# A change to a kernel

A Trainium2 kernel in raw Bass. Each change is traced through the code before it is run; then its result is given, and at the end why.

## The inputs

From the reference program:

~~~python
D_MODEL = 2048
BATCH = 1
SEQ = 256
DEPTH = 1
CTX_LEN = 256
GRID_W = 64
HEAD_DIM = 128
DA_HEADS = 8
DA_HALF = HEAD_DIM // 2
MLA_HEADS = 8
MLA_NOPE = 128
MLA_ROPE = 64
MLA_V = 128
Q_RANK = 384
KV_RANK = 256
ROPE_DIM = 64
ROPE_BASE = 10000.0
D_FF = 5632
CONV_W = 3
N_MOD = 6
EPS = 1e-6
Q_BLOCK = 128
DA_WIDTH = DA_HEADS * HEAD_DIM
MLA_WIDTH = MLA_HEADS * MLA_V
MIX_WIDTH = DA_WIDTH + MLA_WIDTH
MLA_QK = MLA_NOPE + MLA_ROPE
IN_WIDTH = 3 * DA_WIDTH + Q_RANK + KV_RANK + MLA_ROPE
DA_SCALE = 1.0 / math.sqrt(DA_HALF)
MLA_SCALE = 1.0 / math.sqrt(MLA_QK)
DEPTH_2 = 2
DN_QK_HEADS = 8
DN_V_HEADS = 16
DN_DK = 128
DN_DV = 128
DN_CONV = 4
DN_CHUNK = 64
SW_HEADS = 8
SW_PATTERNS = ((128, 1), (512, 4), (2048, 16))
SW_GROUPS = 3
SW_BLOCK = 128
ROPE_THETA = 500000.0
ROPE_DIM_2 = HEAD_DIM // 4
SC_WIDTH = 3072
SC_CONV = 3
A_Q = DN_QK_HEADS * DN_DK
A_K = DN_QK_HEADS * DN_DK
A_V = DN_V_HEADS * DN_DV
A_Z = A_V
B_Q = SW_GROUPS * SW_HEADS * HEAD_DIM
B_Z = B_V
def setup_inputs(seed=0):
    out = dict(first_inputs(seed))
    for name, value in second_inputs(seed + 1).items():
        if name != "x":
            out[name + "_2"] = value
    return out
def setup_inputs(seed=0):
    import zlib
    import numpy as np
    out = dict(_drawn_inputs(seed))
    spreads = {}
    factors = {'norm1_w': 4.827,
     'q_norm_w': 8.0,
     'kv_norm_w': 8.0,
     'lambda_q1': 4.41,
     'lambda_q2': 64.0,
     'lambda_k2': 3.883,
     'subln_w': 3.724,
     'conv_b': 8.0,
     'norm2_w': 4.902}
    for name, (base, spread) in spreads.items():
        noise = np.random.default_rng([zlib.crc32(name.encode()), seed]).standard_normal(out[name].shape)
        drawn = base * np.exp(spread * noise) if base else spread * noise
        out[name] = __import__('jax').numpy.asarray(drawn.astype(out[name].dtype))
    for name, factor in factors.items():
        out[name] = (out[name] * factor).astype(out[name].dtype)
    return out
~~~

## The kernel

This version passes the check below. Parts that the changes do not touch are left out, as marked.

~~~python
import math
from contextlib import ExitStack
import numpy as np
import concourse.bass as bass
from concourse import mybir
F32 = mybir.dt.float32
F32R = mybir.dt.float32r
ALU = mybir.AluOpType
ACT = mybir.ActivationFunctionType
AX = mybir.AxisListType.X
P = 128
SEQ = 256
TILES = SEQ // P
D = 2048
KT = D // P
CHUNK = 512
CT = CHUNK // P
GROUP = 4
RING = 4
# ... lines 20 to 61 left out
N_PROJ = 40
# ... lines 63 to 67 left out
class Count:
    def __init__(self, engine, sem):
        self.engine, self.sem, self.n, self.loop_at = engine, sem, 0, None
    def begin(self, i, first, per_turn):
        self.loop_at = (i, first, per_turn, self.n)
    def end(self, last):
# ... lines 74 to 86 left out
    def __init__(self, w, chunks, groups, pieces, accs, k0=0, both=False):
        self.w, self.chunks, self.groups, self.k0, self.both = w, chunks, groups, k0, both
        self.p0, self.c0 = pieces, accs
        self.per = len(groups)
        self.p1 = pieces + chunks * self.per
        self.c1 = accs + chunks * (2 if both else 1)
def at(v, i, step):
    return v if i is None else v + i * step
def build_program(nc, A, out):
    with ExitStack() as ctx:
        sems = {}
        def sem(name):
            if name not in sems:
                sems[name] = ctx.enter_context(nc.semaphore(name))
            return sems[name]
# ... lines 102 to 104 left out
        def place(name, shape, dt=F32, at=None):
            size = (int(np.prod(shape[1:])) * 4 + 31) // 32 * 32
            off = top[0] if at is None else at
            if at is None:
                top[0] += size
            assert off % 32 == 0 and off + size <= base + SBUF_BYTES, (name, off + size - base - SBUF_BYTES)
            return nc.alloc_sbuf_tensor_at(name, shape, dt, offset=off)
        def region(start, end):
            pos = [start]
            def put(name, shape, dt=F32):
                t = place(name, shape, dt, at=pos[0])
                pos[0] += (int(np.prod(shape[1:])) * 4 + 31) // 32 * 32
                assert pos[0] <= end, (name, pos[0] - end)
                return t
            return put
        raw = [place(f"raw{s}", [P, GROUP, CHUNK]) for s in range(RING)]
# ... lines 121 to 128 stand in the diff
        X0 = top[0]
        X = place("X", [P, TILES, D])
        S0 = top[0]
        stg = [place(f"stg{i}", [P, TILES, CHUNK]) for i in range(2)]
        tmp = place("tmp", [P, 2, CHUNK])
        S1 = top[0]
        ident = place("ident_sb", [P, P])
        NCOL = 311 + 16 + 64 + 16 * 3 + 5
        col = place("col", [P, NCOL])
        stat = place("stat", [P, 32])
# ... lines 139 to 141 left out
        condf = place("condf", [P, KT, 2])
        sel2 = place("sel2", [P, 2])
        sel4 = place("sel4", [P, CT, CT])
        ps = ctx.enter_context(nc.psum_tensor("ps", [P, 8, CHUNK], F32))
# ... lines 146 to 151 left out
        m1 = col[:, pos:pos + 2 * KT].rearrange("p (k j) -> p k j", j=2)
        sh1 = col[:, pos + 2 * KT:pos + 4 * KT].rearrange("p (k j) -> p k j", j=2)
        pos += 4 * KT
# ... lines 155 to 157 left out
        C["eps"] = col[:, pos:pos + 1]
        C["zero"] = col[:, pos + 1:pos + 2]
        C["lam"] = col[:, pos + 2:pos + 3]
        sub02 = col[:, pos + 3:pos + 4]
        C["eps2"] = col[:, pos + 4:pos + 5]
        layers = {}
        pieces, accs = N_PROJ, 0
        def layer(name, w, chunks, n_k, n_groups, k0=0, both=False):
            nonlocal pieces, accs
            layers[name] = Layer(w, chunks, k_groups(n_k, n_groups), pieces, accs, k0, both)
# ... lines 168 to 175 stand in the diff
            layer(name, hyb, chunks, KT, 4)
        layer("hout", A["hyb_w_out_2"][0], 4, 24, 8)
        layer("scin", A["sc_w_in_2"][0], 4 * SC_W // CHUNK, KT, 4)
        layer("scout", A["sc_w_out_2"][0], 4, SC_KT, 8)
        def dram(name, shape):
            return nc.dram_tensor(name, shape, F32, kind="Internal").ap()
        MOD = dram("mod_rows", (2, ADA_COLS, CHUNK))
        PROJ = dram("proj", (2 * SEQ, IN_W))
        PQ = dram("proj_q", (SEQ, HEADS * (NOPE + ROPE)))
        PKV = dram("proj_kv", (2 * SEQ, HEADS * (NOPE + VD)))
# ... lines 186 to 194 left out
        def load_piece(sp, L, p, kt, n_k, c_at, ncols=CHUNK, i=None, step=0):
            s = p % RING
            if p >= N_PROJ + RING or i is not None:
                sp.wait_ge(sem("lo_done"), at(p - RING + 1, i, step))
            k = (L.k0 + kt) * P
            sp.dma_start(raw[s][:, 0:n_k, 0:ncols],
                         L.w[k:k + n_k * P, bass.ds(c_at, ncols)].rearrange("(k p) n -> p k n", p=P)
                         ).then_inc(sem(f"landed{s}"), 16)
        def load_chunk(sp, L, n, c_at, ncols=CHUNK, i=None, step=0, skip=0):
            for g, (kt, n_k) in enumerate(L.groups):
                if g >= skip:
                    load_piece(sp, L, L.p0 + n * L.per + g, kt, n_k, c_at, ncols, i, step)
        def split_hi(act, L, n, g, ncols=CHUNK, i=None, step=0):
            p, n_k = L.p0 + n * L.per + g, L.groups[g][1]
            s = p % RING
            act.wait_ge(sem(f"landed{s}"), at(16 * (p // RING + 1 - LAND0[s]), i, step * 16 // RING))
            act.wait_ge(sem("piece_used"), at(p - RING + 1, i, step))
            nc.scalar.activation(w_hi[s][:, 0:n_k, 0:ncols], raw[s][:, 0:n_k, 0:ncols], ACT.Copy
                                 ).then_inc(sem("hi_done"), 1)
        def split_lo(dve, L, n, g, ncols=CHUNK, i=None, step=0):
            p, n_k = L.p0 + n * L.per + g, L.groups[g][1]
            s = p % RING
            dve.wait_ge(sem("hi_done"), at(p + 1, i, step))
            nc.vector.tensor_tensor(w_lo[s][:, 0:n_k, 0:ncols], raw[s][:, 0:n_k, 0:ncols],
                                    w_hi[s][:, 0:n_k, 0:ncols].bitcast(F32), ALU.subtract
                                    ).then_inc(sem("lo_done"), 1)
        def split_chunk(split, eng, L, n, ncols=CHUNK, i=None, step=0, hooks={}, skip=0):
            for g in range(L.per):
                if g in hooks:
                    hooks[g]()
                if g >= skip:
                    split(eng, L, n, g, ncols, i, step)
# ... lines 227 to 233 stand in the diff
        def matmul_chunk(pe, L, n, c, acts, ncols=CHUNK, i=None, step=0, cstep=0, hooks={}, by_tile=False):
            for j in range(len(acts)):
                wait_acc_free(pe, c + j, i, cstep)
            tail = L.per - RING if by_tile else L.per
            for g, (kt0, n_k) in enumerate(L.groups[:tail]):
                if g in hooks:
                    hooks[g]()
                p = L.p0 + n * L.per + g
                s = p % RING
                pe.wait_ge(sem("lo_done"), at(p + 1, i, step))
                for k in range(n_k):
                    kt = kt0 + k
                    for j, (hi, lo) in enumerate(acts):
                        for t in range(TILES):
                            o = ps[:, acc_pair(c + j) + t, 0:ncols]
                            h, l = hi(kt, t), lo(kt, t)
                            nc.tensor.matmul(o, h, w_hi[s][:, k, 0:ncols], start=kt == 0, stop=False)
                            nc.tensor.matmul(o, h, w_lo[s][:, k, 0:ncols], start=False, stop=False)
                            last = nc.tensor.matmul(o, l, w_hi[s][:, k, 0:ncols], start=False,
                                                    stop=kt == L.groups[-1][0] + L.groups[-1][1] - 1)
                last.then_inc(sem("piece_used"), 1)
            if by_tile:
                hi, lo = acts[0]
                for t in range(TILES):
                    for g, (kt0, n_k) in enumerate(L.groups[tail:]):
                        p = L.p0 + n * L.per + tail + g
                        s = p % RING
                        pe.wait_ge(sem("lo_done"), p + 1)
                        for kt in range(kt0, kt0 + n_k):
                            o = ps[:, acc_pair(c) + t, 0:ncols]
                            h, l, k = hi(kt, t), lo(kt, t), kt - kt0
                            nc.tensor.matmul(o, h, w_hi[s][:, k, 0:ncols], start=kt == 0, stop=False)
                            nc.tensor.matmul(o, h, w_lo[s][:, k, 0:ncols], start=False, stop=False)
                            last = nc.tensor.matmul(o, l, w_hi[s][:, k, 0:ncols], start=False,
                                                    stop=kt == L.groups[-1][0] + L.groups[-1][1] - 1)
                        if t == 1:
                            last.then_inc(sem("piece_used"), 1)
                    if t == 0:
                        last.then_inc(sem("tile_done"), 1)
            if "end" in hooks:
                hooks["end"]()
# ... lines 275 to 279 left out
        def chunk_done(eng, L, n, i=None, step=0):
            eng.wait_ge(sem("piece_used"), at(L.p0 + (n + 1) * L.per, i, step))
# ... lines 282 to 316 left out
        def ada_sp(sp):
# ... lines 318 to 320 left out
            sp.dma_start(ident[:], A["const_ident"]).then_inc(sem("cols_in"), 16)
# ... lines 322 to 355 left out
        def ada_copy(dve, M):
            dve.wait_ge(sem("ada_used"), RING * (M + 1))
# ... lines 358 to 360 left out
        def ada_out(dve, chain, M):
# ... lines 362 to 367 left out
            if part == 1:
                nc.vector.tensor_tensor(scol[:], both, pair(C["b_s1"]), ALU.add).then_inc(sem("cols_out"), 1)
                dve.wait_ge(sem("cols_out"), M + 1)
                chain.done(nc.vector.scalar_tensor_tensor(m1[:, kt, :], scol[:], 1.0, pair(C["norm1_w"]), ALU.add, ALU.mult))
            else:
                nc.vector.tensor_tensor(sh1[:, kt, :], both, pair(C["b_sh1"]), ALU.add).then_inc(sem("cols_out"), 1)
# ... lines 374 to 393 left out
        def z_copy(act, j):
            act.wait_ge(sem("flip_t"), j + 1)
            nc.scalar.activation(z_tile(j).rearrange("p k s -> p (k s)"), ps[:, 7, :], ACT.Copy).then_inc(sem("z_done"), 1)
# ... lines 397 to 412 left out
        def h_high(act, j):
            act.wait_ge(sem("flip_f"), j + 1)
            nc.scalar.activation(h_split(j)[0], tmp_f(j), ACT.Copy).then_inc(sem("flip_hi"), 1)
# ... lines 416 to 524 left out
        def square_part(act, name, src, n, t, k, group=0, junk=None):
            if k >= TILES:
                act.wait_ge(sem("norm_ss"), squares_until(name, k - TILES + 1))
            c = 8 * group + 4 * t + n
            nc.scalar.activation(ps[:, 6 + t, :] if junk is None else junk, src, ACT.Square, accum_out=part[:, c:c + 1]).then_inc(sem("norm_ss"), 1)
        def x_cols(n, t):
            return X[:, t, n * CHUNK:(n + 1) * CHUNK]
        def x_squares(act, name, L, n, tiles=range(TILES)):
            c = L.c0 + n
            for t in tiles:
                if n == 3 and t == 0:
                    act.wait_ge(sem("x_part"), x_part_until(name, 1))
                else:
                    act.wait_ge(sem(f"acc_free{c % 2}"), c // 2 + 1)
                square_part(act, name, x_cols(n, t), n, t, 2 * n + t)
        def sum_parts(dve, name, s_at, squares, group=0):
            dve.wait_ge(sem("norm_ss"), squares_until(name, squares))
            nc.vector.reduce_sum(stat[:, s_at:s_at + TILES], part[:, 8 * group:8 * group + 8].rearrange("p (t n) -> p t n", t=TILES),
                                 AX).then_inc(sem("x_part"), 1)
        def root_act(act, name, k, s_at, n=TILES):
            act.wait_ge(sem("x_part"), x_part_until("n3" if name == "fn" else name, k))
# ... lines 546 to 552 left out
                                     ).then_inc(sem("norm_ss"), 1)
                act.wait_ge(sem("norm_ss"), TILES * NORMS.index(name) + t + 1)
# ... lines 555 to 559 left out
        def norm_diag_dve(dve, name, n, s_at, chain, diag=diag):
# ... lines 561 to 580 left out
        def flip_hooks(pe, L, name, src, right, first_wait, ready=None, first=0):
# ... lines 582 to 589 left out
            def pairs_for(g):
                kt, n_k = L.groups[min(g, L.per - 1)]
# ... lines 592 to 598 left out
        def flip_dve(dve, name, n_pairs, scale, shift, hi, lo, hooks={}):
# ... lines 600 to 639 left out
        def flip_act(act, name, n_pairs, hi):
            for j in range(n_pairs):
                act.wait_ge(sem("flip_f"), copies_before(name) + j + 1)
                nc.scalar.activation(hi[:, 2 * j:2 * j + 2, :], tmp_f(j), ACT.Copy).then_inc(sem("flip_hi"), 1)
# ... lines 644 to 664 left out
        GROUPS = {"in": k_groups(KT, 4), "lat_q": k_groups(KT, 4), "lat_kv": k_groups(KT, 4), "uk": [(0, KV_RANK // P)],
# ... lines 666 to 679 left out
        def piece(p):
            j, g = PIECES[p]
            kind, w, c0, ncols, both, _ = CHUNKS[j]
            kt, n_k = GROUPS[kind][g]
            return w[kt * P:(kt + n_k) * P, c0:c0 + ncols].rearrange("(k p) n -> p k n", p=P), n_k, ncols
        def proj_load(sp, p):
            src, n_k, ncols = piece(p)
            if p >= RAW_PROJ:
                sp.wait_ge(sem("lo_done"), p - RAW_PROJ + 1)
            sp.dma_start(raw[p % RAW_PROJ][:, 0:n_k, 0:ncols], src).then_inc(sem(f"landed{p % RAW_PROJ}"), 16)
# ... lines 690 to 704 left out
        def proj_sp(sp):
# ... lines 706 to 716 left out
            sp.wait_ge(sem("lo_done"), N_PROJ)
# ... lines 718 to 722 left out
        def proj_hi(act, p):
            _, n_k, ncols = piece(p)
            s = p % RING
            if p == 2:
                act.wait_ge(sem("flip_t"), KT)
# ... lines 728 to 730 left out
            if p >= RING:
                act.wait_ge(sem("piece_used"), p - RING + 1)
            nc.scalar.activation(w_hi[s][:, 0:n_k, 0:ncols], raw[p % RAW_PROJ][:, 0:n_k, 0:ncols], ACT.Copy
                                 ).then_inc(sem("hi_done"), 1)
        def proj_lo(dve, p):
            _, n_k, ncols = piece(p)
            s = p % RING
            if p == 2:
                dve.wait_ge(sem("flip_t"), KT)
# ... lines 740 to 742 left out
            nc.vector.tensor_tensor(w_lo[s][:, 0:n_k, 0:ncols], raw[p % RAW_PROJ][:, 0:n_k, 0:ncols],
                                    w_hi[s][:, 0:n_k, 0:ncols].bitcast(F32), ALU.subtract).then_inc(sem("lo_done"), 1)
# ... lines 745 to 748 left out
        def store_act(act, j):
            kind, _, c0, w, both, dst = CHUNKS[j]
            c = ACC[j]
            if kind == "ur":
                act.wait_ge(*proj_free(c))
                act.dma_start(tok(dst[:, c0:c0 + w]), stg[1][:, :, 0:w]).then_inc(sem("stored_c"), 16)
                return
            act.wait_ge(sem("piece_used"), ENDS[j])
# ... lines 757 to 769 left out
            act.dma_start(tok(x_rows[:, c0 + first:c0 + w]), stg[0][:, :, first:w]).then_inc(sem("stored_x"), 16)
            if both:
                act.wait_ge(*proj_free(c + 1))
                act.dma_start(tok(dst[0:SEQ, c0 + first:c0 + w]), stg[1][:, :, first:w]).then_inc(sem("stored_c"), 16)
        def store_dve(dve, j):
            kind, _, _, w, both, _ = CHUNKS[j]
            c = ACC[j] + both
            if both or kind == "ur":
                dve.wait_ge(sem("piece_used"), ENDS[j])
# ... lines 779 to 782 left out
                nc.vector.tensor_copy(stg[1][:, :, 0:w], ps[:, proj_pair(c):proj_pair(c) + 2, 0:w]).then_inc(proj_free(c)[0], 1)
# ... lines 784 to 787 left out
        def lat_stats(act, is_q):
# ... lines 789 to 793 left out
            cols = stat[:, 4 + first:4 + first + len(lat_srcs(is_q))]
            nc.scalar.activation(cols, cols, ACT.Sqrt, bias=C["eps"], scale=1.0 / n).then_inc(sem("lat_rms"), 1)
        def lat_scale(dve, chain, is_q):
            first = 0 if is_q else 2
            dve.wait_ge(sem("lat_rms"), 1 if is_q else 2)
            cols = stat[:, 4 + first:4 + first + len(lat_srcs(is_q))]
# ... lines 800 to 829 left out
        def lat_high(act, ms):
            for m in ms:
                act.wait_ge(sem("flip_f"), LAT0 + m + 1)
                nc.scalar.activation(lat_hi[m][:], lat_f[m % 2][:], ACT.Copy).then_inc(sem("flip_hi"), 1)
# ... lines 834 to 846 left out
        def late_unit(dve, chain, n):
# ... lines 848 to 851 left out
            for k in range(2):
# ... lines 853 to 857 left out
                else:
                    nc.vector.scalar_tensor_tensor(acc, w, cs, acc, ALU.mult, ALU.add).then_inc(sem("late_used"), 1)
# ... lines 860 to 886 left out
        def gate_out(dve, which, bank):
            dve.wait_ge(sem("gate_b_in"), 16 * (which + 1))
            nc.vector.tensor_tensor(gate_rows[which][0:CT, :], ps[0:CT, bank, :], gate_bias[which][0:CT, :],
                                    ALU.add).then_inc(sem("gate_row"), 1)
# ... lines 891 to 893 left out
        def proj_dve(dve, chain):
            dve.wait_ge(sem("flip_lo"), KT)
# ... lines 896 to 920 left out
        def proj_piece(pe, p, steps=None):
            j, g = PIECES[p]
            kind, _, _, ncols, both, _ = CHUNKS[j]
            groups = GROUPS[kind]
            kt0, n_k = groups[g]
            acts = proj_acts(kind)[0:2 if both else 1]
            if steps is None or 0 in steps:
# ... lines 928 to 939 left out
                pe.wait_ge(sem("lo_done"), p + 1)
# ... lines 941 to 950 left out
            if k == n_k - 1:
                last.then_inc(sem("piece_used"), 1)
# ... lines 953 to 1005 left out
        def att_load_v(sp, h, i=None):
# ... lines 1007 to 1022 left out
        def g2_load(sp, kt):
# ... lines 1024 to 1030 left out
            elif RING <= kt < G2_ATT:
                sp.wait_ge(sem("late_used"), N_UNITS + kt - RING + 1)
            sp.dma_start(g2_slot(kt), A["w_ada"][0][kt * P:(kt + 1) * P, 5 * D:6 * D]).then_inc(sem(f"late_in{kt % RING}"), 16)
        def g2_add(dve, kt, c):
            cols = slice(c * CHUNK, (c + 1) * CHUNK)
            w, cs, acc = g2_slot(kt)[:, cols], condf[:, kt, 0:1], g2_run[:, cols]
            if c == 0:
                dve.wait_ge(sem(f"late_in{kt % RING}"), 16 * (N_UNITS // RING + kt // RING + 1))
# ... lines 1039 to 1046 left out
        def g2_total(pe):
            pe.wait_ge(sem("late_used"), N_UNITS + KT)
# ... lines 1049 to 1052 left out
        def att_first_sp(sp, step):
            if step == 0:
                sp.wait_ge(sem("piece_used"), ENDS[UQ_LAST])
# ... lines 1056 to 1070 left out
        def att_sp(sp):
            sp.wait_ge(sem("piece_used"), N_PROJ)
# ... lines 1073 to 1087 left out
            for g, (kt, n_k) in enumerate(WO.groups):
                sp.wait_ge(sem("late_used"), N_UNITS + G2_ATT - RING + g + 1)
# ... lines 1090 to 1092 left out
        def rotate(chain, name, parts, i=None):
# ... lines 1094 to 1111 left out
        def att_rope(pool, chain, h, i=None):
# ... lines 1113 to 1145 left out
        def att_scores(pe, h, t, i=None):
# ... lines 1147 to 1152 left out
            cols = slice(t * P, (t + 1) * P)
# ... lines 1154 to 1200 left out
        def over_heads(eng, emit, chain=None, per=0):
# ... lines 1202 to 1241 left out
        def att_kT(act, h, i=None):
# ... lines 1243 to 1245 left out
            nc.scalar.activation(kT[par][:], ps[:, 5, :], ACT.Copy).then_inc(sem("at_kT"), 1)
# ... lines 1247 to 1286 left out
        def att_max(dve, chain, u, i=None):
# ... lines 1288 to 1295 left out
        def att_weights(dve, chain, u, i=None):
# ... lines 1297 to 1381 left out
        def residual(dve, chain, L, n, m, scaled=False):
# ... lines 1383 to 1389 left out
            cols = slice(n * CHUNK, (n + 1) * CHUNK)
            nc.vector.tensor_tensor(X[:, :, cols], X[:, :, cols], gated[:], ALU.add
                                    ).then_inc(sem(f"acc_free{c % 2}"), 1)
            if scaled:
                dve.wait_ge(sem(f"acc_free{c % 2}"), c // 2 + 1)
                scale_part(dve, n, slice(0, TILES))
        def residual_tile(dve, chain, L, m, t, scaled=False):
# ... lines 1397 to 1407 left out
            if t == 1:
                last.then_inc(sem(f"acc_free{c % 2}"), 1)
                if scaled:
                    dve.wait_ge(sem(f"acc_free{c % 2}"), c // 2 + 1)
# ... lines 1412 to 1414 left out
                last.then_inc(sem("x_part"), 1)
# ... lines 1416 to 1434 left out
                dve.wait_ge(sem("norm_ss"), squares_until("n3", 4 * (n - 1) + 2))
            w = fw_g[n // 2][:, n % 2 * CHUNK:(n % 2 + 1) * CHUNK].unsqueeze(1).to_broadcast([P, tiles.stop - tiles.start, CHUNK])
            nc.vector.tensor_tensor(xg[:, tiles], X[:, tiles, n * CHUNK:(n + 1) * CHUNK], w, ALU.mult).then_inc(sem("x_part"), 1)
        def scaled_squares(act, n, tiles=range(TILES)):
            for t in tiles:
                act.wait_ge(sem("x_part"), x_part_until("n3", n + 1 + (t if n == 3 else 0)))
                square_part(act, "n3", xg[:, t, :], n, t, 4 * n + t)
        def plain_squares(act, n):
            c = DOWN[1].c0 + n
            act.wait_ge(sem(f"acc_free{c % 2}"), c // 2 + 1)
# ... lines 1445 to 1447 left out
        hx = (tile_of(a_hi), tile_of(a_lo))
# ... lines 1449 to 1460 left out
        def presplit(split, eng, L, first=0, n=3, w=CHUNK):
            for g in range(first, n):
                split(eng, L, 0, g, w)
        def wo_act(act):
            for n in range(4):
# ... lines 1466 to 1469 left out
                split_chunk(split_hi, act, WO, n, skip=3 if n == 0 else 0, hooks=hooks)
            root_table(act, 0)
        def wo_dve(dve, chain):
            for n in range(4):
# ... lines 1474 to 1476 left out
                hooks = {1: lambda: adds(0), 2: lambda: adds(2), 3: lambda: (residual(dve, chain, WO, n - 1, n - 1), adds(4)),
                         "end": lambda: adds(6)} if n else {
                    "end": lambda: (flip_lo(dve, "mix", (4, 5), mix_scale, b_hi, b_lo), adds(0, 4),
                                    flip_lo(dve, "mix", (6, 7), mix_scale, b_hi, b_lo), adds(4, 4))}
                split_chunk(split_lo, dve, WO, n, hooks=hooks, skip=3 if n == 0 else 0)
        UP = [layers["up0"], layers["up1"]]
        DOWN = [layers["down0"], layers["down1"]]
        for L in UP:
            assert L.c0 % 2 == 0
        ff = tmp[:].rearrange("p a (k s) -> p (a k) s", s=SEQ)
        def ff_pair(q, j):
            return j + (UP[0].chunks // 2 if q else 0)
        def up_load(sp, q):
            L = UP[q]
            for h in range(2):
                load_chunk(sp, L, h, FF_PARTS[q][0] * P + h * D_FF)
# ... lines 1493 to 1530 stand in the diff
            for k in range(CT):
                last = nc.vector.scalar_tensor_tensor(ff[:, k, 1:SEQ], src[k][:, 0:SEQ - 1], w("conv_w0", k),
                                                      ff[:, k, 1:SEQ], ALU.mult, ALU.add)
            chain.done(last)
            for k in range(CT):
                last = nc.vector.scalar_tensor_tensor(ff[:, k, 0:SEQ - 1], src[k][:, 1:SEQ], w("conv_w2", k),
                                                      ff[:, k, 0:SEQ - 1], ALU.mult, ALU.add)
            last.then_inc(sem("ff_conv"), 1)
        def up_silu(act, q, j, i=None):
            act.wait_ge(sem("ff_conv"), at(ff_pair(q, j) + 1, i, 1))
            nc.scalar.activation(ff, ff, ACT.Silu).then_inc(sem("ff_silu"), 1)
# ... lines 1542 to 1549 stand in the diff
        def up_hi(act, q, j, i=None):
            if j == 0 and i is None and q == 1:
                chunk_done(act, DOWN[0], 3)
            act.wait_ge(sem("ff_mul"), at(ff_pair(q, j) + 1, i, 1))
            nc.scalar.activation(b_tiles(b_hi, j, i), ff, ACT.Copy).then_inc(sem("ff_hi"), 1)
        def up_lo(dve, q, j, i=None):
            dve.wait_ge(sem("ff_hi"), at(ff_pair(q, j) + 1, i, 1))
# ... lines 1557 to 1579 stand in the diff
            split_chunk(split_lo, dve, L, 1)
# ... lines 1581 to 1605 stand in the diff
                split_chunk(split_hi, act, L, n, hooks={
                    5: lambda: (scaled_squares(act, n - 1), plain_squares(act, n - 1))} if q == 1 else {})
        def down_dve(dve, chain, q):
# ... lines 1609 to 1615 stand in the diff
            L = DOWN[q]
# ... lines 1617 to 1624 stand in the diff
            chunk_done(sp, DOWN[1], 3)
            sp.dma_start(final_w[:], A["final_w"].rearrange("(a n) -> a n", a=1).to_broadcast([P, D])
                         ).then_inc(sem("norm_w_in"), 16)
        def final_dve(dve, chain, t):
            if t == 0:
                wait_rms(dve, "fn")
                chain.done(nc.vector.reciprocal(stat[:, 12:14], stat[:, 12:14]))
                dve.wait_ge(sem("norm_w_in"), 48)
            last = nc.vector.scalar_tensor_tensor(X[:, t, :], X[:, t, :], stat[:, 12 + t:13 + t], final_w[:],
                                                  ALU.mult, ALU.mult)
            if t == 1:
                last.then_inc(sem("x3"), 1)
        CV, GT, HO = (layers[n] for n in ("conv0", "gates", "hout"))
        SI, SO = layers["scin"], layers["scout"]
        HYB = [(layers[name], n) for name, chunks in HYBRID for n in range(chunks)]
        HYB_NAMES = [name for name, chunks in HYBRID for n in range(chunks)]
        S_GT = HYB_NAMES.index("gates")
        CONV_AT = [s for s, name in enumerate(HYB_NAMES) if name.startswith("conv")]
        RAW_AT = [s for s, name in enumerate(HYB_NAMES) if name.startswith("raw")]
# ... lines 1644 to 1666 left out
        def acc_freed(s):
            return sem(f"acc_free{acc_of(s) % 2}"), acc_of(s) // 2 + 1
# ... lines 1669 to 1695 left out
            sp.wait_ge(sem("x_part"), x_part_until("n3", 5))
# ... lines 1697 to 1726 left out
        def cv_copy(act, s):
# ... lines 1728 to 1732 left out
            nc.scalar.activation(stg[s % 2][:], ps[:, a:a + 2, :], ACT.Copy).then_inc(freed, 1)
# ... lines 1734 to 1779 left out
        def cv_out(dve, s):
            dve.wait_ge(sem("cv_back"), CONV_AT.index(s) + 1)
            nc.vector.tensor_copy(stg[s % 2][:], ps[:, 6:8, :]).then_inc(sem("cv_out"), 1)
        def cv_store(act, s):
            n = CONV_AT.index(s)
            act.wait_ge(sem("cv_out"), n + 1)
            act.dma_start(tok(CONV[:, n * CHUNK:(n + 1) * CHUNK]), stg[s % 2][:]).then_inc(sem(f"hy_stored{s % 2}"), 16)
# ... lines 1787 to 1795 left out
        def raw_store(act, s):
# ... lines 1797 to 1802 left out
            nc.scalar.activation(stg[s % 2][:], ps[:, a:a + 2, :], ACT.Silu if m in GATED else ACT.Copy).then_inc(freed, 1)
            act.wait_ge(freed, count)
            act.dma_start(tok(RAW[:, m * CHUNK:(m + 1) * CHUNK]), stg[s % 2][:]).then_inc(sem(f"hy_stored{s % 2}"), 16)
# ... lines 1806 to 1925 left out
            nc.scalar.activation(G["sp"][:], G["t0"][:], ACT.Ln, bias=1.0).then_inc(sem("g_act"), 1)
# ... lines 1927 to 1951 left out
        def gates_dve_1(dve):
            chunk_done(dve, GT, 0)
            a = acc_pair(GT.c0)
            freed = sem(f"acc_free{GT.c0 % 2}")
            nc.vector.tensor_copy(g_in[:], ps[:, a:a + 2, 0:2 * NH]).then_inc(freed, 1)
        def gates_dve_2(dve):
            dve.wait_ge(sem(f"acc_free{GT.c0 % 2}"), GT.c0 // 2 + 1)
            dve.wait_ge(sem("gates_in"), 16 * 6)
            dt = dt_b[:].unsqueeze(1).to_broadcast([P, TILES, NH])
            nc.vector.tensor_tensor(G["z"][:], g_in[:, :, NH:], dt, ALU.add).then_inc(sem("g_dve"), 1)
        def gates_dve_3(dve, chain):
            dve.wait_ge(sem("g_act"), 5)
            chain.done(nc.vector.scalar_tensor_tensor(G["sp"][:], G["z"][:], 0.0, G["sp"][:], ALU.max, ALU.add))
# ... lines 1965 to 2037 left out
        def blk_copy(act, h):
# ... lines 2039 to 2041 left out
            nc.scalar.activation(dqkT[h % 2][:].rearrange("p j s -> p (j s)"), ps[:, 4, :], ACT.Copy).then_inc(sem("blk_T"), 1)
# ... lines 2043 to 2193 left out
        def joint_sp(sp):
            sp.wait_ge(sem("piece_used"), HO.p0 - 2)
# ... lines 2196 to 2200 left out
            sp.wait_ge(sem("piece_used"), HO.p0 - 1)
            sp.dma_start(sw_mask[:], A["const_sw_mask"]).then_inc(sem("sw_mask_in"), 16)
            sp.wait_ge(sem("piece_used"), HO.p0)
# ... lines 2204 to 2221 left out
        def dl_scale(pool, h):
# ... lines 2223 to 2235 left out
            if h == 2:
                pool.wait_ge(sem("piece_used"), HO.p0)
# ... lines 2238 to 2260 left out
        def out_gate(pool, k):
            cols = slice(k * CHUNK, (k + 1) * CHUNK)
# ... lines 2263 to 2265 left out
            nc.gpsimd.tensor_tensor(sq_o[:], o_all[:, :, cols], o_all[:, :, cols], ALU.mult).then_inc(sem("out_pool"), 1)
            pool.wait_ge(sem(f"z_in{k % 2}"), 16 * (k // 2 + 1))
            pool.wait_ge(sem("out_pool"), 2 * k + 1)
            nc.gpsimd.tensor_tensor(o_all[:, :, cols], o_all[:, :, cols], z_a[k % 2][:], ALU.mult).then_inc(sem("out_pool"), 1)
# ... lines 2270 to 2412 left out
        def fill_act(act, fill):
# ... lines 2414 to 2417 left out
            if kind == "sw":
                if h >= 2:
                    act.wait_ge(sem("sw_sc"), 2 * (h - 1))
                nc.scalar.activation(sqkT[h % 2][:, part * CHUNK:(part + 1) * CHUNK], ps[:, 6, :], ACT.Copy).then_inc(sem("sw_T"), 1)
# ... lines 2422 to 2439 left out
        def sw_wT(act, u):
# ... lines 2441 to 2443 left out
            nc.scalar.activation(sw_pT[u % 2][:].rearrange("p k q -> p (k q)"), ps[:, 7, 0:SEQ], ACT.Copy).then_inc(sem("sw_wT"), 1)
# ... lines 2445 to 2506 left out
        def sw_weights(dve, chain, u):
# ... lines 2508 to 2511 left out
            nc.vector.tensor_tensor(s_[:, 0:SEQ], s_[:, 0:SEQ], s_[:, 2 * SEQ:3 * SEQ], ALU.add).then_inc(sem("sw_w"), 1)
# ... lines 2513 to 2526 left out
        def joint_dve(dve, chain):
            for s in range(SLOTS):
# ... lines 2529 to 2531 left out
                if s == 0:
                    dve.wait_ge(sem("piece_used"), HO.p0)
# ... lines 2534 to 2577 left out
        def plain_residual_tile(dve, L, t):
# ... lines 2579 to 2581 left out
            last.then_inc(sem(f"acc_free{c % 2}" if t else "x_part"), 1)
        def plain_residual(dve, L, n):
            c = L.c0 + n
            chunk_done(dve, L, n)
            cols = slice(n * CHUNK, (n + 1) * CHUNK)
            nc.vector.tensor_tensor(X[:, :, cols], X[:, :, cols], ps[:, acc_pair(c):acc_pair(c) + 2, :], ALU.add
                                    ).then_inc(sem(f"acc_free{c % 2}"), 1)
        def plain_pe(pe, L, skip_wait=None):
            for n in range(4):
                matmul_chunk(pe, L, n, L.c0 + n, [mix], hooks=skip_wait if n == 0 and skip_wait else {}, by_tile=n == 3)
        def plain_sp(sp, L, skip=0):
# ... lines 2593 to 2599 left out
        def plain_act(act, L, skip, norm, hooks={}):
# ... lines 2601 to 2606 left out
        def plain_dve(dve, L, skip, hooks={}):
# ... lines 2608 to 2614 left out
        SB = 4 * SI.per
# ... lines 2616 to 2618 left out
        def sc_freed(n):
            return sem(f"acc_free{(SI.c0 + n) % 2}")
# ... lines 2621 to 2627 left out
        def sc_c(act, i=None):
# ... lines 2629 to 2631 left out
            nc.scalar.activation(stg[0][:], sc_acc(0), ACT.Copy).then_inc(sc_freed(0), 1)
        def sc_u(dve, i=None):
            chunk_done(dve, SI, 1, i, SB)
            dve.wait_ge(sc_freed(0), at(SI.c0 // 2 + 1, i, 2))
            nc.vector.tensor_tensor(stg[0][:], stg[0][:], sc_acc(1), ALU.mult).then_inc(sc_freed(1), 1)
        def sc_b(act, i=None):
# ... lines 2638 to 2640 left out
            nc.scalar.activation(stg[1][:], sc_acc(2), ACT.Copy).then_inc(sc_freed(2), 1)
        def sc_z(act, i):
            act.wait_ge(sem("piece_used"), at(SI.p0, i, SB))
            nc.scalar.activation(tmp[:], sc_acc(3), ACT.Silu).then_inc(sc_freed(3), 1)
        def sc_bz(dve, i):
            dve.wait_ge(sc_freed(3), i * 2 + ((SI.c0 + 3) // 2 - 1))
            nc.vector.tensor_tensor(stg[1][:], stg[1][:], tmp[:], ALU.mult).then_inc(sem("sc_bz"), 1)
# ... lines 2648 to 2658 left out
        def sc_conv(dve, chain, i):
# ... lines 2660 to 2664 left out
            nc.vector.tensor_tensor(tmp[:], tmp[:], ps[:, 6:8, :], ALU.mult).then_inc(sem("sc_mul"), 1)
        def sc_hi(act, i):
            act.wait_ge(sem("sc_mul"), i)
            nc.scalar.activation(b_hi[:, bass.ds(i * CT - CT, CT), :], ff, ACT.Copy).then_inc(sem("sc_hi"), 1)
# ... lines 2669 to 2673 left out
        def sc_act(act):
            def turn(i, first_skip=0):
                kw = dict(i=i, step=SB)
# ... lines 2677 to 2683 left out
        def sc_dve(dve, chain):
            def turn(i, first_skip=0):
                kw = dict(i=i, step=SB)
# ... lines 2687 to 2698 left out
        def sc_pe(pe, first_hooks):
            def turn(i):
                kw = dict(i=i, step=SB, cstep=4)
# ... lines 2702 to 2707 left out
            with pe.Fori(1, 2) as i:
                kw = dict(i=i, step=SB, cstep=4)
# ... lines 2710 to 2724 left out
        def last_sp(sp):
# ... lines 2726 to 2728 left out
            for k in range(3):
                t, cols = (0, slice(0, D)) if k == 0 else (1, slice((k - 1) * D // 2, k * D // 2))
                sp.wait_ge(sem("y_out"), k + 1)
                sp.dma_start(out[t * P:(t + 1) * P, cols], y_out[:, t, cols]).then_inc(sem("out_stored"), 16)
# ... lines 2733 to 2736 left out
                dve.wait_ge(sem("norm_ss"), squares_until("ln", 7 + t))
                r = stat[:, 18 + t:19 + t]
                nc.vector.reduce_sum(r, part[:, 4 * t:4 * t + 4], AX).then_inc(sem("x_part"), 1)
# ... lines 2740 to 2868 left out
        def _(pe):
# ... lines 2870 to 2874 left out
            up_pe(pe, 0, flip_hooks(pe, UP[0], "n2", x_at, lambda t: diag[:, t, :], lambda: wait_diag(pe, "n2")))
# ... lines 2876 to 2883 left out
def constants():
# ... lines 2885 to 2890 left out
    rows, cols = np.arange(SEQ) // 64, np.arange(SEQ) % 64
# ... lines 2892 to 2936 left out
~~~

## The check

Each version is built for the chip and then run in the instruction-level simulator with its race detector on. The run must end, and the outputs must be finite and agree with the reference within bounds. A version can fail by a data race, a semaphore race, a deadlock, NaN or inf, wrong values, a read of memory that it has not written, or a refusal by the build. The simulator fills memory that was never written with NaN and refuses most reads of bytes that still belong to an earlier tile.

## Change 1, to the kernel above

~~~diff
--- before.py
+++ after.py
@@ -121,8 +121,8 @@
         w_hi = [place(f"w_hi{s}", [P, GROUP, CHUNK], F32R) for s in range(RING)]
         w_lo = [place(f"w_lo{s}", [P, GROUP, CHUNK], F32R) for s in range(RING)]
         A0 = top[0]
-        a_hi = place("a_hi", [P, KT, SEQ], F32R)
-        a_lo = place("a_lo", [P, KT, SEQ], F32R)
+        a_hl = place("a_hl", [P, 2, KT, SEQ], F32R)
+        a_hi, a_lo = a_hl[:, 0], a_hl[:, 1]
         B0 = top[0]
         b_hi = place("b_hi", [P, MIX_KT, SEQ], F32R)
         b_lo = place("b_lo", [P, MIX_KT, SEQ], F32R)
@@ -168,8 +168,10 @@
             pieces, accs = layers[name].p1, layers[name].c1
         layer("wo", A["w_o"][0], 4, KT, 4)
         layer("up0", A["w_up"][0], 12, KT, 4)
+        accs = layers["wo"].c1
         layer("down0", A["w_down"][0], 4, 24, 8, k0=0)
         layer("up1", A["w_up"][0], 10, KT, 4)
+        accs = layers["down0"].c1
         layer("down1", A["w_down"][0], 4, 20, 8, k0=24)
         hyb = A["hyb_w_in_2"][0]
         for name, chunks in HYBRID:
@@ -227,7 +229,7 @@
             if "end" in hooks:
                 hooks["end"]()
         def acc_pair(c):
-            return 2 * (c % 2)
+            return 2 * (c % 2) + (4 if c == layers["down1"].c0 else 0)
         def wait_acc_free(pe, c, i=None, cstep=0):
             if c // 2 > 0 or i is not None:
                 pe.wait_ge(sem(f"acc_free{c % 2}"), at(c // 2, i, cstep // 2))
@@ -1493,38 +1495,62 @@
             with sp.Fori(1, L.chunks // 2) as i:
                 for h in range(2):
                     load_chunk(sp, L, h, i * CHUNK + (FF_PARTS[q][0] * P + h * D_FF), i=i, step=2 * L.per)
-        def up_copy(act, q, n, i=None):
-            L = UP[q]
+        def up_bank(q, h):
+            return 4 * (q ^ h)
+        def ff_count(q, h, j, i=None):
+            return at(2 * ff_pair(q, j) + h + 1, i, 2)
+        def ff_of(h):
+            return stg[h][:].rearrange("p a (k s) -> p (a k) s", s=SEQ)
+        def up_part(act, q, n, i=None):
+            L, h = UP[q], n % 2
             chunk_done(act, L, n, i, 2 * L.per)
             done = ff_pair(q, n // 2)
             if done >= 1 or i is not None:
-                act.wait_ge(sem(f"ff_flip{n % 2}"), at(done, i, 1))
+                act.wait_ge(sem(("ff_conv", "ff_mul")[h]), at(done, i, 1))
             if q == 1 and n == 0 and i is None:
                 act.wait_ge(sem("res_mul"), 8)
-            c = L.c0 + n
-            nc.scalar.activation(stg[n % 2][:], ps[:, acc_pair(c):acc_pair(c) + 2, :], ACT.Copy
-                                 ).then_inc(sem(f"acc_free{c % 2}"), 1)
-        def up_flip(pe, q, n, i=None):
-            c = UP[q].c0 + n
-            done = ff_pair(q, n // 2)
-            pe.wait_ge(sem(f"acc_free{c % 2}"), at(c // 2 + 1, i, 1))
-            if done >= 1 or i is not None:
-                pe.wait_ge(sem(("ff_conv", "ff_mul")[n % 2]), at(done, i, 1))
-            for k in range(CT):
-                for t in range(TILES):
-                    last = nc.tensor.transpose(ps[:, 4 + 2 * (n % 2) + k // 2, (k % 2) * SEQ + t * P:(k % 2) * SEQ + (t + 1) * P],
-                                               stg[n % 2][:, t, k * P:(k + 1) * P], ident[:])
-            last.then_inc(sem(f"ff_flip{n % 2}"), 1)
+            b = up_bank(q, h)
+            nc.scalar.activation(ff_of(h), ps[:, b:b + CT, SEQ:2 * SEQ], ACT.Copy).then_inc(sem("ff_part"), 1)
+        def up_sum(dve, q, h, j, i=None):
+            dve.wait_ge(sem("ff_part"), ff_count(q, h, j, i))
+            b = up_bank(q, h)
+            nc.vector.tensor_tensor(ff_of(h), ff_of(h), ps[:, b:b + CT, 0:SEQ], ALU.add).then_inc(sem("ff_sum"), 1)
+        def up_chunk(pe, q, h, i=None, hooks={}):
+            L, b0 = UP[q], up_bank(q, h)
+            if i is not None:
+                pe.wait_ge(sem("ff_sum"), ff_count(q, h, -1, i))
+            elif b0 == 0:
+                pe.wait_ge(sem("acc_free0"), L.c0 // 2)
+                pe.wait_ge(sem("acc_free1"), L.c0 // 2)
+            elif q == 1:
+                pe.wait_ge(sem("ff_sum"), ff_count(1, 1, -1))
+            for g, (kt0, n_k) in enumerate(L.groups):
+                if g in hooks:
+                    hooks[g]()
+                p = L.p0 + h * L.per + g
+                s = p % RING
+                pe.wait_ge(sem("lo_done"), at(p + 1, i, 2 * L.per))
+                for kt in range(kt0, kt0 + n_k):
+                    for b in range(CT):
+                        o = ps[:, b0 + b, :].rearrange("p (a s) -> p a s", s=SEQ)
+                        cols = slice(b * P, (b + 1) * P)
+                        end = kt == KT - 1
+                        if not end:
+                            nc.tensor.matmul(o, w_hi[s][:, kt - kt0, cols], a_hl[:, :, kt, :], start=kt == 0, stop=False)
+                        last = nc.tensor.matmul(o[:, 0, :], w_lo[s][:, kt - kt0, cols], a_hl[:, 0, kt, :], start=False, stop=False)
+                        if end:
+                            last = nc.tensor.matmul(o, w_hi[s][:, kt - kt0, cols], a_hl[:, :, kt, :], start=False, stop=True)
+                last.then_inc(sem("piece_used"), 1)
         def up_conv(dve, chain, q, j, i=None):
             done = ff_pair(q, j)
-            dve.wait_ge(sem("ff_flip0"), at(done + 1, i, 1))
+            dve.wait_ge(sem("ff_sum"), ff_count(q, 0, j, i))
             if done >= 1 or i is not None:
                 dve.wait_ge(sem("ff_lo"), at(done, i, 1))
             kt = FF_PARTS[q][0] + j * CT if i is None else i * CT + (FF_PARTS[q][0] + j * CT)
             def w(name, k):
                 a = kt + k
                 return C[name][:, bass.ds(a, 1)]
-            src = [ps[:, 4 + k // 2, (k % 2) * SEQ:(k % 2 + 1) * SEQ] for k in range(CT)]
+            src = [ff_of(0)[:, k, :] for k in range(CT)]
             for k in range(CT):
                 last = nc.vector.tensor_scalar(ff[:, k, :], src[k], w("conv_w1", k), w("conv_b", k), ALU.mult, ALU.add)
             chain.done(last)
@@ -1542,8 +1568,8 @@
         def up_mul(dve, q, j, i=None):
             done = ff_pair(q, j)
             dve.wait_ge(sem("ff_silu"), at(done + 1, i, 1))
-            dve.wait_ge(sem("ff_flip1"), at(done + 1, i, 1))
-            nc.vector.tensor_tensor(tmp[:], tmp[:], ps[:, 6:8, :], ALU.mult).then_inc(sem("ff_mul"), 1)
+            dve.wait_ge(sem("ff_sum"), ff_count(q, 1, j, i))
+            nc.vector.tensor_tensor(tmp[:], tmp[:], stg[1][:], ALU.mult).then_inc(sem("ff_mul"), 1)
         def b_tiles(buf, j, i):
             a = j * CT if i is None else i * CT + j * CT
             return buf[:, bass.ds(a, CT), :]
@@ -1557,23 +1583,21 @@
             nc.vector.tensor_tensor(b_tiles(b_lo, j, i), ff, b_tiles(b_hi, j, i).bitcast(F32), ALU.subtract
                                     ).then_inc(sem("ff_lo"), 1)
         def up_pe(pe, q, hooks={}):
-            L = UP[q]
             for h in range(2):
-                matmul_chunk(pe, L, h, L.c0 + h, [hx], hooks={} if h else hooks)
-            with pe.Fori(1, L.chunks // 2) as i:
-                kw = dict(i=i, step=2 * L.per, cstep=2)
-                matmul_chunk(pe, L, 0, L.c0, [hx], hooks={2: lambda: up_flip(pe, q, -2, i), "end": lambda: up_flip(pe, q, -1, i)}, **kw)
-                matmul_chunk(pe, L, 1, L.c0 + 1, [hx], **kw)
+                up_chunk(pe, q, h, hooks={} if h else hooks)
+            with pe.Fori(1, UP[q].chunks // 2) as i:
+                for h in range(2):
+                    up_chunk(pe, q, h, i)
         def up_act(act, q, skip, first_hook=None):
             L = UP[q]
             split_chunk(split_hi, act, L, 0, skip=skip)
-            split_chunk(split_hi, act, L, 1, hooks={3: lambda: up_copy(act, q, 0)})
+            split_chunk(split_hi, act, L, 1, hooks={3: lambda: up_part(act, q, 0)})
             with act.Fori(1, L.chunks // 2) as i:
                 kw = dict(i=i, step=2 * L.per)
-                split_chunk(split_hi, act, L, 0, hooks={3: lambda: up_copy(act, q, -1, i)}, **kw)
+                split_chunk(split_hi, act, L, 0, hooks={3: lambda: up_part(act, q, -1, i)}, **kw)
                 split_chunk(split_hi, act, L, 1, hooks={
                     1: lambda: up_silu(act, q, -1, i),
-                    3: lambda: (up_hi(act, q, -1, i), up_copy(act, q, 0, i))}, **kw)
+                    3: lambda: (up_hi(act, q, -1, i), up_part(act, q, 0, i))}, **kw)
         def up_dve(dve, chain, q, skip, first_hooks={}):
             L = UP[q]
             split_chunk(split_lo, dve, L, 0, skip=skip, hooks=first_hooks)
@@ -1581,25 +1605,28 @@
             with dve.Fori(1, L.chunks // 2) as i:
                 kw = dict(i=i, step=2 * L.per)
                 chain.begin(i, 1, 2)
-                split_chunk(split_lo, dve, L, 0, hooks={"end": lambda: up_conv(dve, chain, q, -1, i)}, **kw)
+                split_chunk(split_lo, dve, L, 0, hooks={
+                    1: lambda: up_sum(dve, q, 0, -1, i),
+                    "end": lambda: (up_sum(dve, q, 1, -1, i), up_conv(dve, chain, q, -1, i))}, **kw)
                 split_chunk(split_lo, dve, L, 1, hooks={2: lambda: up_mul(dve, q, -1, i), "end": lambda: up_lo(dve, q, -1, i)}, **kw)
                 chain.end(L.chunks // 2)
         def down_pe(pe, q):
             L, U = DOWN[q], UP[q]
             last = U.chunks // 2 - 1
-            up_flip(pe, q, U.chunks - 2)
-            up_flip(pe, q, U.chunks - 1)
+            pe.wait_ge(sem("ff_sum"), ff_count(q, 0, last))
             def own_inputs():
                 pe.wait_ge(sem("ff_lo"), ff_pair(q, last) + 1)
             first = next(g for g, (kt, n) in enumerate(L.groups) if kt + n > last * CT)
             pe.wait_ge(sem("ff_lo"), ff_pair(q, last))
             for n in range(4):
+                if n == 1:
+                    pe.wait_ge(sem("ff_sum"), ff_count(q, 1, last))
                 matmul_chunk(pe, L, n, L.c0 + n, [mix], hooks={first: own_inputs} if n == 0 else {}, by_tile=q == 1 and n == 3)
         def down_act(act, q):
             L, U = DOWN[q], UP[q]
             last = U.chunks // 2 - 1
             split_chunk(split_hi, act, L, 0, hooks={
-                3: lambda: (up_copy(act, q, U.chunks - 1), up_silu(act, q, last)), 4: lambda: up_hi(act, q, last)})
+                3: lambda: (up_part(act, q, U.chunks - 1), up_silu(act, q, last)), 4: lambda: up_hi(act, q, last)})
             if q == 1:
                 scale_act(act)
             for n in range(1, 4):
@@ -1609,7 +1636,8 @@
             L, U = DOWN[q], UP[q]
             last = U.chunks // 2 - 1
             split_chunk(split_lo, dve, L, 0, hooks={
-                3: lambda: (up_conv(dve, chain, q, last), up_mul(dve, q, last)), 4: lambda: up_lo(dve, q, last)})
+                1: lambda: up_sum(dve, q, 0, last),
+                3: lambda: (up_sum(dve, q, 1, last), up_conv(dve, chain, q, last), up_mul(dve, q, last)), 4: lambda: up_lo(dve, q, last)})
             for n in range(1, 4):
                 split_chunk(split_lo, dve, L, n, hooks={3: lambda: residual(dve, chain, L, n - 1, 4 + 4 * q + n - 1, scaled=q == 1)})
         def down_sp(sp, q):
@@ -1617,8 +1645,7 @@
             for n in range(4):
                 load_chunk(sp, L, n, n * CHUNK)
                 if n == 0:
-                    sp.wait_ge(sem("ff_flip0"), ff_pair(q, UP[q].chunks // 2 - 1) + 1)
-                    sp.wait_ge(sem("ff_flip1"), ff_pair(q, UP[q].chunks // 2 - 1) + 1)
+                    sp.wait_ge(sem("ff_mul"), ff_pair(q, UP[q].chunks // 2 - 1) + 1)
                 gate_load(sp, 4 + 4 * q + n, 1, n)
         final_w = place("final_w_sb", [P, D], at=B0)
         def final_sp(sp):
~~~

### Trace

1. Hunks in order.
- a_hi and a_lo become halves of one tensor a_hl [P, 2, KT, SEQ].
- The acc counter is reset after up0 and after up1.
- acc_pair adds 4 for down1.c0.
- up_copy and up_flip go. up_part (ACT), up_sum (DVE) and up_chunk (PE) come in, with semaphores ff_part and ff_sum, over banks 0-3 and 4-7.
- up_conv and up_mul read stg instead of PSUM.
- up_pe, up_act, up_dve, down_pe, down_act, down_dve and down_sp are rewired. ff_flip0 and ff_flip1 disappear, as do acc_free increments in the up layers.

2. Space. The old pair took 2 × 16 × 256 × 4 = 32768 bytes per partition. a_hl takes 2·16·256·4 = 32768 at the same A0, so a_lo keeps its address and nothing grows. Views such as `a_hl[:, 0]` are [P, KT, SEQ], which suits tile_of and slice users. The other users of a_hi are left out.

3. Numbers. wo has accs 0-3 and pieces 40-55. up0 has c0 = 4 and pieces 56-103. down0 now has c0 = 4 and pieces 104-135. up1 has c0 = 8 and pieces 136-175. down1 has c0 = 8 and pieces 176-207. hyb starts at acc 12 instead of 34, so parity is kept. The assert `L.c0 % 2 == 0` holds for 4 and 8.

4. Do acc_free counts match, now that up adds none? wo gives 2 per semaphore, down0 raises each to 4, down1 to 6. down0 n=0, c=4, waits 2. down1 n=0, c=8, waits 4, and n=2, c=10, waits 5, which residual n=0 supplies. hyb c=12 waits 6. residual with scaled=True waits `c // 2 + 1` = 5 for c=8, its own increment. All are reachable and exact.

5. Is acc_pair(8) hit by another user? Up no longer calls it, down0 ends at 7 and hyb begins at 12. The writer in matmul_chunk and residual of down1 n=0 both use the function and get banks 4,5. proj_pair's body is left out.

6. Matmul legality. The stationary operand is `w_hi[s][:, kt - kt0, cols]`, [128, 128] F32R. The moving operand is `a_hl[:, :, kt, :]`, [128, 2, 256], 512 columns. The output is one bank, 512 fp32, which meets the one-bank limit of the Trainium skill's PSUM page. w_lo writes o[:, 0, :], 256 columns of the same bank.

7. Accumulation. For kt=0 the w_hi matmul with start=True covers the whole bank and comes first, setting every bit. The w_lo matmul then adds to the first half. At kt=15 w_lo comes first and w_hi, full width, carries stop=True. The PSUM page says first_mm clears bits per bank and quadrant; each of the four banks holds one group, so interleaving over b harms nothing. First half = w_hi·a_hi + w_lo·a_hi, second half = w_hi·a_lo. These are the old three products.

8. Layout. Bank b holds channels b·128 to b·128+127 by token. ff_of(h) is [P, 4, 256], and `ps[:, b:b + CT, SEQ:2 * SEQ]` is [P, 4, 256]. up_sum adds cols 0:256. Then src[k] is channel block k over 256 tokens, as the transposes formerly gave it. up_mul multiplies tmp by stg[1], both in (k s) order. up_sum has one PSUM and one SBUF input, legal for VectorE.

9. Counts for up0. Prologue up_part(0) makes ff_part 1. Turn i=1: up_part(-1) has h=1, `chunk_done` = 56 + 8 = 64, ff_mul wait 0, ff_part 2. up_part(0, 1) waits piece_used 68 and ff_conv 1, ff_part 3. On DVE, up_sum h=0 waits -2+1+2 = 1, h=1 waits 2. Turn 3: waits 5 and 6. Turn 5: 9 and 10. In down_dve: 11 and 12. up_conv waits 1 in turn 1, and up_mul waits 2. Each wait names the exact producing instruction.

10. Can ACT overwrite stg early? stg[0] for pair i waits ff_conv ≥ i, incremented by the last conv instruction of pair i-1; the earlier ones are before it in the strict FIFO and covered by chain. stg[1] waits ff_mul ≥ i-1 for pair i-1. Both readers are covered.

11. PSUM reuse in the loop. PE h=0, turn i, waits ff_sum 2i-1; h=1 waits 2i. ff_sum follows ff_part, so ACT and DVE reads are both finished before banks are rewritten. ACT and DVE never read one bank together within a chunk, since up_sum waits for ff_part. Separate chunks use separate groups of four banks.

12. Prologue of up0. h=0 writes banks 0-3 after acc_free0 and acc_free1 reach 2. h=1 writes banks 4-7 with no wait. Are n2 flips still being read there? The flips lie in h=0's hooks, and its matmuls, through the last group, need all of a_hl, whose low half is produced from data DVE already took from PSUM. Bodies of flip_hooks are left out, but a_lo cannot be used before flip_lo. The n2 squares in banks 6,7 precede the norm factor that diag needs. up_chunk ignores an "end" hook; the visible pairs_for works by group index, and whether flip_hooks returns such a key is not shown.

13. up1. h=0 takes banks 4-7 and waits 2·5+2 = 12, all of up0's sums. h=1 takes banks 0-3 and waits acc_free 4 and 4, the four down0 residuals. Turn 1 h=0 waits 13. up_part(1, 0) waits ff_conv 6 and res_mul 8, as up_copy protected stg from the gate use.

14. down_pe. q=0: ff_sum 11 frees banks 0-3 and 12 is taken at n=1. q=1: ff_sum 21 frees banks 4-7, n=0 writes 4,5; before n=1 it waits 22, which frees 0-3 for pairs 2,3, then 0,1, then 2,3. Squares' junk in banks 6,7 comes after sum 21, since ACT reaches it after chunk 0 of down1.

15. Deadlock in a middle turn. PE h=0 needs sum 2i-1, which DVE issues after lo g0 of turn i. That needs hi g0, which needs piece_used p0+8i-3, from the previous chunk. up_part(-1, i) on ACT needs the previous chunk whole, whose pieces are already split. DVE's sum of h=1 comes after lo g3, and hi g3 follows up_part. DVE's up_mul at g2 needs silu at ACT's g1, which needs conv, issued earlier. No cycle.

16. Drain into down0. DVE g1: sum 11, already part 11. DVE g3: sum 12 needs ACT's hook 3 up_part(11), which waits ff_mul 5 and piece_used 104. ACT then waits ff_conv 6 in silu; DVE runs conv, then mul. hi g4 needs piece_used 105, from PE after sum 11 and ff_lo 5. own_inputs enters at g=6. Clear.

17. down_sp now waits ff_mul 6 (11 for q=1) before gate_load. stg's last readers are conv and mul, and ff_mul follows both through silu. Mul needs only pieces up to g2 of down, already requested, so SP cannot block it. Chain still has two done calls per turn, matching `chain.begin(i, 1, 2)`.

18. Weighing: the riskiest new access is down1 chunk 0 in banks 4,5 beside the last up1 pair; `pe.wait_ge(sem("ff_sum"), ff_count(q, 0, last))` closes it. What remains are unseen users of a_hi, flip_hooks' keys and proj_pair. No printed line fails, so a pass is forecast.

Verdict before the run: it passes the check (chance of passing: 87 in 100).

### Result

The version passed the check. It also gave the right result on a Trainium2 chip.

## Why change 1 passed

A near version failed with a data race:

~~~text
PsumBankConflict: PSUM bank conflict (core 0): Activation WRITE(ps) and the earlier PE WRITE(ps) both use PSUM bank 6, partitions 0-31, and nothing orders them: the earlier instruction is PE instruction #6127 and engine Activation is only synchronized with PE instructions through #6102.
Prior Instruction I-13631 :  PE Matmult out=[dt.float32@ps_set+3072:[[4096, 128], [1, 512]]] in=[dt.float32r@w_hi2_55_set+512:[[2048, 128], [1, 512]], dt.float32r@b_hi_62_set+1536:[[6144, 128], [1, 128]]] start_tensor_calc=False stop_tensor_calc=False tile_size=(128, 128) tile_position=(0, 0) 
[cut]
~~~

From that version to this one:

~~~diff
--- before.py
+++ after.py
@@ -230,5 +230,5 @@
                 hooks["end"]()
         def acc_pair(c):
-            return 2 * (c % 2) + (4 if c - layers["down1"].c0 in (0, 1) else 0)
+            return 2 * (c % 2) + (4 if c == layers["down1"].c0 else 0)
         def wait_acc_free(pe, c, i=None, cstep=0):
             if c // 2 > 0 or i is not None:
@@ -1620,6 +1620,6 @@
             pe.wait_ge(sem("ff_lo"), ff_pair(q, last))
             for n in range(4):
-                if q == 1 and n == 2:
-                    pe.wait_ge(sem("ff_sum"), ff_count(1, 1, last))
+                if n == 1:
+                    pe.wait_ge(sem("ff_sum"), ff_count(q, 1, last))
                 matmul_chunk(pe, L, n, L.c0 + n, [mix], hooks={first: own_inputs} if n == 0 else {}, by_tile=q == 1 and n == 3)
         def down_act(act, q):
~~~

The tight place is the start of down1. With q=1, `up_bank` returns `4 * (q ^ h)`, so the last `h == 1` chunk of up1 still sits in banks 0-3 while `h == 0` has used 4-7. Chunk 0 of down1 therefore goes to banks 4 and 5 through `(4 if c == layers["down1"].c0 else 0)`, after `ff_sum` reaches 21. Before chunk 1, `pe.wait_ge(sem("ff_sum"), ff_count(q, 1, last))` waits for 22, so banks 2,3, then 0,1, then 2,3 are free.

Banks 6 and 7 must stay clear: `square_part` writes `ps[:, 6 + t, :]` when `junk` is None, and in down1 ACT squares chunk n-1 while PE fills chunk n. The near version sent c0+1 to banks 6 and 7 as well and took the wait only before n=2. Its message names PE I-13631 at `ps_set+3072`, which is 3072/512 = bank 6, reading `b_hi`, against an Activation write. That instruction is not printed; it is likely the squares of chunk 0.

The rule is in the message and on the PSUM page: two engines on one bank and quadrant need an order. By that page the overlap raises an error on trn2; the near version on a chip is not run.

The trace in hindsight. The forecast was right. Step 14 decided it: it counted 21 and 22 and placed the four down1 chunks at 4,5, then 2,3, 0,1, 2,3, with the square junk in 6,7. It did not say outright that chunk 1 staying out of 6 and 7 is what keeps PE off the junk writes. Step 12 rested on the unprinted `flip_hooks` and a guess at flip order, step 5 left `proj_pair` open, and step 2 left the other users of `a_hi` open. The pass settles these for the simulator, and the correct chip result agrees for the run made.

To carry over. When a change moves an accumulator to other PSUM banks, list every engine's scratch writes to those banks while it is live, such as the junk output of a squares pass, and check that a wait orders each bank's previous reader before the first matmul.
